# A change to a kernel

A Trainium2 kernel in raw Bass. Each change is traced through the code before it is run; then its result is given, and at the end why.

## The inputs

From the reference program:

~~~python
D_MODEL = 1024
BATCH = 1
SEQ = 256
DEPTH = 2
CHUNK = 64
Q_BLOCK = 128
PLE_DIM = 256
MLA_HEADS = 4
MLA_NOPE = 64
MLA_ROPE = 32
MLA_V = 64
MLA_Q_RANK = 192
MLA_KV_RANK = 128
ROPE_THETA = 10000.0
DIFF_HEADS = 4
DIFF_QK = 64
DIFF_V = 2 * DIFF_QK
SB_HEADS = 4
SB_D = 64
REL_BUCKETS = 32
REL_MAX_DIST = 128
N_EXPERTS = 16
N_GROUPS = 4
EXPERTS_PER_GROUP = N_EXPERTS // N_GROUPS
TOP_K = 2
D_EXPERT = 512
MLA_IN = MLA_Q_RANK + MLA_KV_RANK + MLA_ROPE
DIFF_IN = 2 * DIFF_HEADS * 2 * DIFF_QK + DIFF_HEADS * DIFF_V
SB_IN = 3 * SB_HEADS * SB_D
D_IN = MLA_IN + DIFF_IN + SB_IN
D_MIX = MLA_HEADS * MLA_V + DIFF_HEADS * DIFF_V + SB_HEADS * SB_D
DEEPNORM_ALPHA = (2 * DEPTH) ** 0.25
DEEPNORM_BETA = (8 * DEPTH) ** -0.25
EPS = 1e-5
NEG_INF = -1e30
GLA_HEADS = 4
GLA_DK = 128
GLA_DV = 128
GLA_QK = GLA_HEADS * GLA_DK
GLA_V = GLA_HEADS * GLA_DV
GLA_GATE_RANK = 16
GLA_GATE_NORM = 16.0
GLA_CHUNK = 64
GMLP_GROUPS = 4
GMLP_GROUP_CH = 128
GMLP_CHUNK = 128
MOBA_HEADS = 4
def setup_inputs(seed=0):
    out = dict(first_inputs(seed))
    for name, value in second_inputs(seed + 1).items():
        if name != "x":
            out[name + "_2"] = value
    return out
def setup_inputs(seed=0):
    import zlib
    import numpy as np
    out = dict(_drawn_inputs(seed))
    spreads = {}
    factors = {'mla_q_norm': 8.0,
     'mla_kv_norm': 4.767,
     'w_gate_up_2': 2.763,
     'b_gate_2': 7.772,
     'gla_norm_w_2': 27.333,
     'gmlp_ln_g_2': 51.629,
     'gmlp_ln_b_2': 48.596,
     'gmlp_b_s_2': 2.992}
    for name, (base, spread) in spreads.items():
        noise = np.random.default_rng([zlib.crc32(name.encode()), seed]).standard_normal(out[name].shape)
        drawn = base * np.exp(spread * noise) if base else spread * noise
        out[name] = __import__('jax').numpy.asarray(drawn.astype(out[name].dtype))
    for name, factor in factors.items():
        out[name] = (out[name] * factor).astype(out[name].dtype)
    return out
~~~

## The kernel

This version passes the check below. Parts that the changes do not touch are left out, as marked.

~~~python
from contextlib import ExitStack
import numpy as np
import concourse.mybir as mybir
F32 = mybir.dt.float32
F32R = mybir.dt.float32r
I32 = mybir.dt.int32
ALU = mybir.AluOpType
ACT = mybir.ActivationFunctionType
AX = mybir.AxisListType
P = 128
S = 256
NT = S // P
# ... lines 13 to 28 left out
C_IDENT, C_TRI, C_ONES, C_SBKEEP, C_SBNEG, C_CAUSAL, C_CHUNK, C_SCAN, C_COL, C_RANK, C_SWAP, C_IOTA = (
# ... lines 30 to 33 left out
def constants():
# ... lines 35 to 43 left out
    scan = np.ones(256, np.float32)
# ... lines 45 to 105 left out
        for i in range(3):
            for half in range(2):
                pair(f"branch gate {i}{half}", w, GL + i * D + 512 * half)
            for half in range(2):
                add(f"branch {i}{half}", a["w_branch_2"][l, i], 0, 4, 512 * half, 512)
        for i in range(4):
            rows(f"w_out {i}", a["w_out_2"][l], 256 * i)
        cols("ff1 0", a["w_ff1_2"][l], 0)
        for i in range(16):
            if i + 1 < 16:
                cols(f"ff1 {i + 1}", a["w_ff1_2"][l], 256 * (i + 1))
            rows(f"ff2 {i}", a["w_ff2_2"][l], 256 * i)
    return plan
def add_experts(plan, a, l):
    for e in range(N_EXP + 1):
        for i in range(2 if e < N_EXP else 0):
            for n in ("gate", "up"):
                w = a["w_" + n][l, e][:, 256 * i:256 * i + 256]
                plan.append((f"{n} {e} {i} {l}", w.rearrange("(k p) n -> p k n", p=P), KD, 256))
        for half in range(2 if e > 0 else 0):
            w = a["w_down"][l, e - 1][:, 512 * half:512 * half + 512]
            plan.append((f"down {e - 1} {half} {l}", w.rearrange("(k p) n -> p k n", p=P), 4, 512))
class Signals:
    def __init__(self, make):
        self.make, self.sems, self.value = make, {}, {}
        self.restart()
    def restart(self, counted=False):
        self.count, self.counted = {}, counted
    def sem(self, name):
        if name not in self.sems:
            self.sems[name] = self.make(name)
        return self.sems[name]
    def mark(self, name, *label, by=1):
        self.count[name] = self.count.get(name, 0) + by
        if label:
            self.value[name, label] = self.count[name]
        return self.sem(name), by
    def landing(self, name, *label):
        return self.mark(name, *label, by=16)
    def also(self, name, *label):
        self.value[name, label] = self.count[name]
    def at(self, name, *label):
        return self.sem(name), self.value[name, label] if self.counted else 1
    def now(self, name):
        return self.sem(name), self.count.get(name, 0)
class Banks:
    def __init__(self, signals):
        self.signals, self.first = signals, {}
        self.restart()
    def restart(self):
        self.turn, self.former = 0, [()] * 8
    def hold(self, pe, label, banks, by):
        for sig, old in sorted({f for b in banks for f in self.former[b]}):
            pe.wait_ge(*self.signals.at(sig, old))
        for b in banks:
            self.former[b] = tuple((sig, label) for sig in by.split())
        self.first[label] = banks[0]
        return banks[0]
    def take(self, pe, label, by, n=1, among=8):
        b = self.turn % among
        if b + n > among:
# ... lines 167 to 172 stand in the diff
    def same(self, *_, **__):
        return self
    wait_ge = then_inc = dma_start = matmul = transpose = activation = tensor_tensor = tensor_scalar = same
    scalar_tensor_tensor = tensor_copy = tensor_reduce = tensor_tensor_scan = reciprocal = memset = affine_select = same
def take_steps(steps, n):
    for _ in range(n):
        next(steps, None)
def build(nc, a, out):
    with ExitStack() as ctx:
        def sb(name, shape, dt=F32):
            return ctx.enter_context(nc.sbuf_tensor(name, shape, dt))
        sig = Signals(lambda name: ctx.enter_context(nc.semaphore(name)))
        banks = Banks(sig)
        UNIT = 2048
        NRAW, NSPLIT = 3, 3
        raw = sb("weights_raw", [P, NRAW, UNIT])
        w_hi = sb("weights_hi", [P, NSPLIT, UNIT], F32R)
        w_lo = sb("weights_lo", [P, NSPLIT, UNIT], F32R)
        pslot = sb("params", [P, UNIT])
        const = sb("const", [P, N_CONST])
        h = sb("h", [P, NT, D])
        hT = (sb("hT_hi", [P, KD, S], F32R), sb("hT_lo", [P, KD, S], F32R))
        junk = sb("junk", [P, D])
        rope_tab = sb("rope_tab", [P, 4, S])
        bias8 = sb("bias8", [P, 4, 384])
        small = sb("small", [P, 256])
        ARENA = 13568
        arena = sb("arena", [P, ARENA])
        opa = (sb("opa_hi", [P, KD, S], F32R), sb("opa_lo", [P, KD, S], F32R))
        opb = (sb("opb_hi", [P, 4, S], F32R), sb("opb_lo", [P, 4, S], F32R))
        one_hot, gT = sb("one_hot", [16, 16], F32R), sb("slot_T", [16, S], F32R)
        y_e = (sb("expert_rows_hi", [P, 512], F32R), sb("expert_rows_lo", [P, 512], F32R))
        rw_s = (sb("rw_hi", [P, KD, 16], F32R), sb("rw_lo", [P, KD, 16], F32R))
        lr_s = rw_s
        posq_i = sb("posq_i", [P, NT], I32)
        relb = sb("relb", [P, 32, 4])
        b1cols = sb("b1cols", [P, DEPTH, 4])
        b2cols = sb("b2cols", [P, DEPTH, 5])
        lam = sb("lam", [P, DEPTH, 4])
        rb_row = sb("rb_row", [P, 16])
        flags = sb("second_pass_flags", [P, DEPTH], I32)
        PS = ctx.enter_context(nc.psum_tensor("PS", [P, 8, 512], F32))
        ident = const[:, C_IDENT:C_IDENT + P]
        tri, ones = const[:, C_TRI:C_TRI + P], const[:, C_ONES:C_ONES + P]
        before = const[:, C_SBKEEP:C_SBKEEP + P]
        chunk_mask = const[0:64, C_CHUNK:C_CHUNK + 64]
        swap32 = const[0:32, C_SWAP:C_SWAP + 32]
        col = lambda i: const[:, C_COL + i:C_COL + i + 1]
        cos1, sin1, cos2, sin2 = (rope_tab[:, i, :] for i in range(4))
        def mem(start, n):
            assert start + n <= ARENA
            return arena[:, start:start + n]
        def acc(t):
            return PS[:, 4 + 2 * t:6 + 2 * t, :].rearrange("p b n -> p (b n)")
        def two_banks(b, n=4):
            return PS[:, b:b + 2, :].rearrange("p b n -> p (b n)").rearrange("p (h s) -> p h s", h=n)
        def one_bank(b, n):
            return PS[:, b, :].rearrange("p (h s) -> p h s", h=n)
        def at_k(pair, k, c0, c1):
            return pair[0][:, k, c0:c1], pair[1][:, k, c0:c1]
        plan = weight_plan(a)
        place = {name: u for u, (name, *_) in enumerate(plan)}
        assert len(place) == len(plan)
        class Unit:
            def __init__(self, u):
                self.u, (self.name, _, self.k, self.n) = u, plan[u]
                size = self.k * self.n
                self.raw, d = u % NRAW, u % NSPLIT
                self.x = raw[:, self.raw, 0:size]
                self.flat = w_hi[:, d, 0:size], w_lo[:, d, 0:size]
                self.pair = tuple(v.rearrange("p (k n) -> p k n", k=self.k) for v in self.flat)
                self.halves = (0, size // 2), (size // 2, size)
        units = [Unit(u) for u in range(len(plan))]
        class Feed:
            def __init__(self, engine, part):
                self.engine, self.part, self.used, self.made = engine, part, 0, 0
            def __call__(self, *names):
                for name in names:
                    assert units[self.used].name == name, (units[self.used].name, name)
                    while self.made < min(self.used + NSPLIT, len(units)):
                        self.part(self.engine, units[self.made])
                        self.made += 1
                    self.used += 1
        def load_unit(sp, u):
            if u.u >= NRAW:
                sp.wait_ge(*sig.at("w_lo", u.u - NRAW, 1))
            sp.dma_start(u.x.rearrange("p (k n) -> p k n", k=u.k), plan[u.u][1]).then_inc(
                *sig.landing(f"raw{u.raw}_loaded", u.u))
        def split_scalar(act, u):
            act.wait_ge(*sig.at(f"raw{u.raw}_loaded", u.u))
            if u.u >= NSPLIT:
                act.wait_ge(*sig.at("ps", units[u.u - NSPLIT].name))
            for i, (c, e) in enumerate(u.halves):
                act.activation(u.flat[0][:, c:e], u.x[:, c:e], ACT.Copy).then_inc(*sig.mark("w_hi", u.u, i))
        def split_vector(dve, u):
            for i, (c, e) in enumerate(u.halves):
                dve.wait_ge(*sig.at("w_hi", u.u, i))
                dve.tensor_tensor(u.flat[1][:, c:e], u.x[:, c:e], u.flat[0][:, c:e].bitcast(F32),
                                  ALU.subtract).then_inc(*sig.mark("w_lo", u.u, i))
        def use(pe, name):
            u = units[place[name]]
            pe.wait_ge(*sig.at("w_hi", u.u, 1))
            return u
        def lo_ready(pe, u):
            pe.wait_ge(*sig.at("w_lo", u.u, 1))
        def weights_still(pe, o, u, w, x, start, stop, fresh):
            pe.matmul(o, w[0], x[0], start=start, stop=False)
            pe.matmul(o, w[0], x[1], start=False, stop=False)
            if fresh:
                lo_ready(pe, u)
            return pe.matmul(o, w[1], x[0], start=False, stop=stop)
        def rows_still(pe, o, u, x, w, start, stop, fresh):
            pe.matmul(o, x[0], w[0], start=start, stop=False)
            if fresh:
                lo_ready(pe, u)
            pe.matmul(o, x[0], w[1], start=False, stop=False)
            return pe.matmul(o, x[1], w[0], start=False, stop=stop)
        def product3(pe, o, x, y, start, stop):
# ... lines 291 to 296 stand in the diff
        def project_T(pe, names, x, by, KC=KD, among=8):
            for name in names:
                u = use(pe, name)
                b = banks.take(pe, name, by, among=among)
                for j in range(u.n // P):
                    for k in range(KC):
                        last = weights_still(pe, PS[:, b, j * S:(j + 1) * S], u, at_k(u.pair, k, j * P, (j + 1) * P),
                                             at_k(x, k, 0, S), k == 0, k == KC - 1, j == k == 0)
                last.then_inc(*sig.mark("ps", name))
        def project_T_wide(pe, names, x, by, KC=KD, among=8):
            for name in names:
                u = use(pe, name)
                for c in range(2):
                    b = banks.take(pe, f"{name} c{c}", by, among=among)
                    for j in range(2):
                        w0 = (2 * c + j) * P
                        for k in range(KC):
                            last = weights_still(pe, PS[:, b, j * S:(j + 1) * S], u, at_k(u.pair, k, w0, w0 + P),
                                                 at_k(x, k, 0, S), k == 0, k == KC - 1, c == j == k == 0)
                    last.then_inc(*sig.mark("ps", f"{name} c{c}"))
                sig.also("ps", name)
        def project_rows(pe, label, names, n, x, by, among=8):
            b = [banks.take(pe, f"{label} t{t}", by, among=among) for t in range(NT)]
            k0 = 0
            for name in names:
                u = use(pe, name)
                for t in range(NT):
                    for k in range(u.k):
                        kk = k0 + k
                        last = rows_still(pe, PS[:, b[t], 0:n], u, at_k(x, kk, t * P, (t + 1) * P), at_k(u.pair, k, 0, n),
                                          kk == 0, kk == KD - 1, t == k == 0)
                    if t == 0 and name == names[-1]:
                        last.then_inc(*sig.mark("ps", f"{label} t0"))
                last.then_inc(*sig.mark("ps", name))
                k0 += u.k
            sig.also("ps", f"{label} t1")
        def accumulate_rows(pe, names, x, k_of, label, first, final, ready=(), turns=False):
            if first:
                for t in range(NT):
                    banks.hold(pe, f"{label} t{t}", (4 + 2 * t, 5 + 2 * t), "dve_took")
            groups = [(n,) for n in names[:-2]] + [names[-2:]] if turns else [(n,) for n in names]
            begun = not first
            for group in groups:
                for t in range(NT):
                    kk = k_of
                    for i, name in enumerate(group):
                        u = units[place[name]]
                        if t == 0:
                            use(pe, name)
                            if i < len(ready):
                                pe.wait_ge(*ready[i])
                        sp = final and name == names[-1]
                        for half in range(2):
                            for k in range(u.k):
                                last = rows_still(pe, PS[:, 4 + 2 * t + half, :], u,
                                                  at_k(x, kk + k, t * P, (t + 1) * P),
                                                  at_k(u.pair, k, 512 * half, 512 * half + 512), not begun and k == 0,
                                                  sp and k == u.k - 1, t == half == k == 0)
                        kk += u.k
                        if t == NT - 1:
                            last.then_inc(*sig.mark("ps", name))
                        elif sp:
                            last.then_inc(*sig.mark("ps", f"{label} t0"))
# ... lines 360 to 367 stand in the diff
                    for j in range(4):
                        k = half * 4 + j
                        last = transpose(pe, PS[:, b, j * P:(j + 1) * P], h[:, t, k * P:(k + 1) * P])
                    last.then_inc(*sig.mark("ps", f"{label} T{t}{half}"))
        def turn_probs(pe, label, source, base, ok):
            pe.wait_ge(*ok)
            for hd in range(4):
                if hd in (0, 2):
                    banks.hold(pe, f"{label} turn{hd // 2}", (base + hd, base + hd + 1), "act_took" if hd == 0 else "dve_took")
                for s_ in range(3):
                    last = transpose(pe, PS[:, base + hd, s_ * P:(s_ + 1) * P], source[:, hd, s_ * P:(s_ + 1) * P])
                if hd in (1, 3):
                    last.then_inc(*sig.mark("ps", f"{label} turn{hd // 2}"))
        def values_T(pe, o, v, w, hd):
            pe.matmul(o[:, 0:S], v[:, 0, hd, :], w[:, hd, 0:S], start=True, stop=False)
            return pe.matmul(o[:, P:S], v[:, 1, hd, :], w[:, hd, S:384], start=False, stop=True)
        def seg(t):
            return (0, P) if t == 0 else (P, S)
        def score_view(b, t):
            nb = 1 if t == 0 else 2
            return PS[:, b:b + nb, :].rearrange("p b n -> p (b n)").rearrange("p (h n) -> p h n", h=4)
        def scores(pe, label, t, kq, among=8):
            n = seg(t)[1]
            b = banks.take(pe, label, "act_took", n=1 if t == 0 else 2, among=among)
            for hd in range(4):
                q, k = kq(hd, t, n)
                last = pe.matmul(score_view(b, t)[:, hd, :], q, k, start=True, stop=True)
            last.then_inc(*sig.mark("ps", label))
        def project_takes(e, feed, names, who, put):
            for i, name in enumerate(names):
                feed(name)
                if put is not None:
                    e.wait_ge(*sig.at("ps", name))
                    put(PS[:, banks.of(name), :].rearrange("p (j s) -> p j s", j=2), 2 * i).then_inc(*sig.mark(who, name))
        def rows_takes(e, feed, label, names, who, put):
            feed(*names)
            if put is not None:
                for t in range(NT):
                    e.wait_ge(*sig.at("ps", f"{label} t{t}"))
                    put(PS[:, banks.of(f"{label} t{t}"), :], t).then_inc(*sig.mark(who, f"{label} t{t}"))
        def hi_part(act, hi, view):
            return act.activation(hi, view, ACT.Copy)
        def lo_part(dve, lo, view, hi):
            return dve.tensor_tensor(lo, view, hi.bitcast(F32), ALU.subtract)
        def turned_slices(t, half):
            return slice(None), slice(half * 4, half * 4 + 4), slice(t * P, (t + 1) * P)
        def rows_to_T_scalar(act, label):
            for t in range(NT):
                for half in range(2):
                    name = f"{label} T{t}{half}"
                    act.wait_ge(*sig.at("ps", name))
                    hi_part(act, hT[0][turned_slices(t, half)], one_bank(banks.of(name), 4)).then_inc(*sig.mark("hT_hi", name))
        def rows_to_T_vector(dve, label):
            for t in range(NT):
                for half in range(2):
                    name, sl = f"{label} T{t}{half}", turned_slices(t, half)
                    dve.wait_ge(*sig.at("hT_hi", name))
                    lo_part(dve, hT[1][sl], one_bank(banks.of(name), 4), hT[0][sl]).then_inc(*sig.mark("dve_took", name))
        gained = mem(6144, NT * D).rearrange("p (t d) -> p t d", t=NT)
        stat = [small[:, 8 * t:8 * t + 8] for t in range(NT)]
# ... lines 428 to 481 left out
        def turn_takes(e, label, base, i, dst, put):
            e.wait_ge(*sig.at("ps", f"{label} turn{i}"))
# ... lines 484 to 633 left out
            return sqkT[64 * (hd % 2):64 * (hd % 2) + 64, hd // 2, :]
        def sb_k(hd):
            return sqkT[64 * (hd % 2):64 * (hd % 2) + 64, 2 + hd // 2, :]
        def half_rows(b, hd):
            return PS[64 * (hd % 2):64 * (hd % 2) + 64, b, (hd // 2) * S:(hd // 2 + 1) * S]
        def tensor_block1(pe, l):
            L = lambda *names: tuple(f"{n} {l}" for n in names)
            n_ = lambda name: f"{name} {l}"
            taker = "act_took" if l == 0 else "dve_took"
            pe.wait_ge(*(sig.at("xT_dve", 1) if l == 0 else sig.at("dve_took", f"ln2 {l - 1} T11")))
            project_T(pe, L("sb q", "sb k"), hT, "act_took")
            project_rows(pe, n_("sb v"), L("sb v"), 256, hT, taker)
            project_rows(pe, n_("mla 0"), L("mla 0"), 256, hT, "act_took")
            u = use(pe, n_("mla 1"))
            b = banks.take(pe, n_("mla 1 c"), "act_took")
            for t in range(NT):
                for k in range(KD):
                    last = rows_still(pe, PS[:, b, t * 64:t * 64 + 64], u, at_k(hT, k, t * P, (t + 1) * P),
                                      at_k(u.pair, k, 0, 64), k == 0, k == KD - 1, t == k == 0)
            last.then_inc(*sig.mark("ps", n_("mla 1 c")))
            b = banks.take(pe, n_("mla 1 r"), "act_took")
            for k in range(KD):
                last = weights_still(pe, PS[0:32, b, 0:S], u, at_k(u.pair, k, 64, 96), at_k(hT, k, 0, S), k == 0,
                                     k == KD - 1, False)
            last.then_inc(*sig.mark("ps", n_("mla 1")))
            sig.also("ps", n_("mla 1 r"))
            if l == 0:
                pe.wait_ge(*sig.at("tables_in", "all"))
            pe.wait_ge(*sig.at("act_took", n_("mla 1 r")))
            b = banks.take(pe, n_("kr swap"), "dve_took")
            pe.matmul(PS[64:96, b, 0:S], swap32, kraw, start=True, stop=True).then_inc(*sig.mark("ps", n_("kr swap")))
            project_T(pe, L("diff q0"), hT, taker)
            for t in range(NT):
                pe.wait_ge(*sig.at("mla_dve", n_(f"rows {t}")))
                b = banks.take(pe, n_(f"crow T{t}"), "act_took")
                transpose(pe, PS[:, b, 0:P], crow[:, t, 0:P])
                transpose(pe, PS[0:64, b, P:2 * P], crow[:, t, P:Q_RANK])
                transpose(pe, PS[:, b, 2 * P:3 * P], crow[:, t, Q_RANK:]).then_inc(*sig.mark("ps", n_(f"crow T{t}")))
            pe.wait_ge(*sig.at("mla_pool", n_("up weights")))
            pe.wait_ge(*sig.at("act_took", n_("crow T1")))
            b = banks.take(pe, n_("mla qv"), "act_took dve_took", n=2)
            for hd in range(4):
                qv = two_banks(b)[:, hd, :]
                pe.matmul(qv, su_q[:, 0, hd, :], cqT[:, 0, :], start=True, stop=False)
                last = pe.matmul(qv, su_q[0:64, 1, hd, :], cqT[0:64, 1, :], start=False, stop=True)
            last.then_inc(*sig.mark("ps", n_("mla qv")))
            b = banks.take(pe, n_("mla k"), "act_took")
            for c in range(2):
                last = pe.matmul(PS[:, b, c * S:(c + 1) * S], su_kn[:, 2 * c:2 * c + 2, :].rearrange("p h n -> p (h n)"),
                                 ckvT, start=True, stop=True)
            last.then_inc(*sig.mark("ps", n_("mla k")))
            b = banks.take(pe, n_("mla v"), "act_took")
            for t in range(NT):
                last = pe.matmul(PS[:, b, t * S:(t + 1) * S], ckvT[:, t * P:(t + 1) * P],
                                 su_vn.rearrange("p h n -> p (h n)"), start=True, stop=True)
            last.then_inc(*sig.mark("ps", n_("mla v")))
            for taken in ("sb q", "sb k"):
                pe.wait_ge(*sig.at("act_took", n_(taken)))
            banks.hold(pe, n_("sb z"), (0, 1, 2, 3), "act_took")
            for hd in range(4):
                pe.matmul(PS[:, hd, 0:S], sb_k(hd)[:, 0:P], sb_q(hd), start=True, stop=True)
                last = pe.matmul(PS[:, hd, S:384], sb_k(hd)[:, P:S], sb_q(hd)[:, P:S], start=True, stop=True)
# ... lines 696 to 701 stand in the diff
                pe.matmul(PS[:, 4 + hd, P:S], ones, sp_[:, hd, S:384], start=False, stop=True)
                last = pe.matmul(PS[:, 4 + hd, S:384], tri, sp_[:, hd, S:384], start=True, stop=True)
            last.then_inc(*sig.mark("ps", n_("sb later")))
            project_T(pe, L("diff k0"), hT, "act_took")
            b = banks.take(pe, n_("sb y"), "act_took dve_took")
            pe.wait_ge(*sig.at("sb_act", n_("weights")))
            pe.wait_ge(*sig.at(taker, n_("sb v") + " t1"))
            for hd in range(4):
                last = values_T(pe, half_rows(b, hd), sv, z, hd)
            last.then_inc(*sig.mark("ps", n_("sb y")))
            pe.wait_ge(*sig.at("act_took", n_("mla v")))
            pe.wait_ge(*sig.at("mla_dve", n_("q rope")))
            for t in range(NT):
                scores(pe, n_(f"mla s{t}"), t, lambda hd, t, n: (qf[0:96, hd, t * P:(t + 1) * P], kf[0:96, hd, 0:n]))
            project_T(pe, L("diff k1"), hT, "act_took")
            turn_probs(pe, n_("mla"), M1, 4, sig.at("mla_dve", n_("mla s1") + " probs"))
            project_rows(pe, n_("diff v"), L("diff v0", "diff v1"), 512, hT, taker)
            b = banks.take(pe, n_("mla y"), "act_took dve_took", among=4)
            pe.wait_ge(*sig.at("act_took", n_("mla") + " turn0"))
            pe.wait_ge(*sig.at("dve_took", n_("mla") + " turn1"))
            for hd in range(4):
                last = values_T(pe, half_rows(b, hd), mv, MT, hd)
            last.then_inc(*sig.mark("ps", n_("mla y")))
            pe.wait_ge(*sig.at("dve_took", n_("sb y")))
            accumulate_rows(pe, L("w_o 3"), opa, 6, n_("ln1"), True, False)
            pe.wait_ge(*sig.at("dve_took", n_("mla y")))
            accumulate_rows(pe, L("w_o 0"), opa, 0, n_("ln1"), False, False)
            for taken in (n_("diff q0"), n_("diff q1"), n_("diff v") + " t1"):
                pe.wait_ge(*sig.at(taker, taken))
            for taken in ("diff k0", "diff k1"):
                pe.wait_ge(*sig.at("act_took", n_(taken)))
            for t in range(NT):
                for m in range(2):
# ... lines 735 to 740 stand in the diff
            for t in range(NT):
                b = banks.take(pe, n_(f"diff o{t}"), "act_took", among=4)
                for hd in range(4):
                    o = one_bank(b, 4)[:, hd, :]
                    last = pe.matmul(o, AT[:, hd, t * P:(t + 1) * P], dv[:, 0, hd, :], start=True, stop=t == 0)
# ... lines 746 to 751 stand in the diff
                for hd in range(4):
                    last = transpose(pe, PS[:, b, hd * P:(hd + 1) * P], orow1[:, t, hd, :])
                last.then_inc(*sig.mark("ps", n_(f"diff y{t}")))
            pe.wait_ge(*sig.at("diff_dve", n_("y lo 1")))
            accumulate_rows(pe, L("w_o 1", "w_o 2"), opa, 2, n_("ln1"), False, True)
            pe.wait_ge(*sig.at("ple_dve", n_("p")))
            u = use(pe, n_("ple proj"))
            for half in range(2):
                for t in range(NT):
                    b = banks.take(pe, n_(f"ple proj {half}{t}"), "act_took", among=4)
                    for k in range(2):
                        last = rows_still(pe, PS[:, b, :], u, at_k(opb, k, t * P, (t + 1) * P),
                                          at_k(u.pair, k, 512 * half, 512 * half + 512), k == 0, k == 1, half == t == k == 0)
                    last.then_inc(*sig.mark("ps", n_(f"ple proj {half}{t}")))
            sig.also("ps", n_("ple proj"))
            rows_to_T(pe, n_("ln1"))
        def scalar_block1(act, feed, tables, l):
            L = lambda *names: tuple(f"{n} {l}" for n in names)
            n_ = lambda name: f"{name} {l}"
            copy = lambda o, i: act.activation(o, i, ACT.Copy)
            into = lambda dst: lambda view, c: copy(dst[:, c:c + 2, :], view)
            mine = lambda put: put if l == 0 else None
            project_takes(act, feed, L("sb q"), "act_took", into(sqkT))
            project_takes(act, feed, L("sb k"), "act_took", into(sqkT[:, 2:4, :]))
            take_steps(tables, 1)
            rows_takes(act, feed, n_("sb v"), L("sb v"), "act_took", mine(
                lambda view, t: copy(sv[:, t, :, :], view[:, 0:256].rearrange("p (h d) -> p h d", h=4))))
            take_steps(tables, 2)
            rows_takes(act, feed, n_("mla 0"), L("mla 0"), "act_took", lambda view, t: copy(crow[:, t, 0:256], view[:, 0:256]))
            feed(n_("mla 1"))
            act.wait_ge(*sig.at("ps", n_("mla 1 c")))
            copy(crow[:, :, 256:320], PS[:, banks.of(n_("mla 1 c")), 0:128].rearrange("p (t n) -> p t n", t=NT)).then_inc(
                *sig.mark("act_took", n_("mla 1 c")))
            if l == 0:
                act.wait_ge(*sig.at("small_in", "all"))
                act.wait_ge(*sig.at("tables_in", "all"))
                hi_part(act, one_hot[:, :], const[0:16, C_IDENT:C_IDENT + 16])
                hi_part(act, rw_s[0][:, :, :], rw[:, :, :]).then_inc(*sig.mark("rw_act", 0))
            act.wait_ge(*sig.at("ps", n_("mla 1 r")))
            copy(kraw, PS[0:32, banks.of(n_("mla 1 r")), 0:S]).then_inc(*sig.mark("act_took", n_("mla 1 r")))
            if l == 0:
                act.wait_ge(*sig.at("tab_dve", "lambdas"))
            act.wait_ge(*sig.now("act_took"))
            for t in range(NT):
                squares(act, crow[:, t, 0:Q_RANK], ms[:, 2 * t:2 * t + 1])
                squares(act, crow[:, t, Q_RANK:], ms[:, 2 * t + 1:2 * t + 2], n_("mla squares"))
            project_takes(act, feed, L("diff q0"), "act_took", mine(into(dqT)))
            g = b1cols[:, l, :]
            for t in range(NT):
                act.wait_ge(*sig.at("ps", n_(f"crow T{t}")))
                b, s = banks.of(n_(f"crow T{t}")), slice(t * P, (t + 1) * P)
                act.activation(cqT[:, 0, s], PS[:, b, 0:P], ACT.Copy, scale=g[:, 0:1])
                act.activation(cqT[0:64, 1, s], PS[0:64, b, P:2 * P], ACT.Copy, scale=g[0:64, 1:2])
                act.activation(ckvT[:, s], PS[:, b, 2 * P:3 * P], ACT.Copy, scale=g[:, 2:3]).then_inc(
                    *sig.mark("act_took", n_(f"crow T{t}")))
            act.wait_ge(*sig.at("ps", n_("mla qv")))
            copy(qf[0:64, :, :], two_banks(banks.of(n_("mla qv")))[0:64, :, :]).then_inc(*sig.mark("act_took", n_("mla qv")))
            act.wait_ge(*sig.at("ps", n_("mla k")))
            kview = PS[:, banks.of(n_("mla k")), :].rearrange("p (c s) -> p c s", c=2)
            k4 = kf.rearrange("p (c j) s -> p c j s", j=2)
# ... lines 812 to 1027 left out
        def tensor_experts(pe, l):
# ... lines 1029 to 1049 left out
            pe.matmul(PS[:, b, 16:32], ones, pick1[:, 0, :], start=False, stop=True)
            pe.matmul(PS[:, b, 32:48], ones, pick1[:, 0, :], start=True, stop=False)
            pe.matmul(PS[:, b, 32:48], ones, pick1[:, 1, :], start=False, stop=True).then_inc(*sig.mark("ps", n_("counts")))
# ... lines 1053 to 1092 left out
            def turn_hidden(e_):
                b = banks.take(pe, n_(f"turn {e_}"), "dve_took", among=4)
# ... lines 1095 to 1097 left out
                last.then_inc(*sig.mark("ps", n_(f"turn {e_}")))
            def down(e_, half):
# ... lines 1100 to 1102 left out
                if half == 0:
                    pe.wait_ge(*sig.at("dve_took", n_(f"turn {e_}")))
# ... lines 1105 to 1108 left out
            def add_to_tokens(e_, half):
# ... lines 1110 to 1112 left out
                for t in range(NT):
# ... lines 1114 to 1116 left out
                    if t == 0 and half == 1 and e_ == N_EXP - 1:
                        last.then_inc(*sig.mark("ps", n_("ln2") + " t0"))
# ... lines 1119 to 1121 left out
            banks.turn = 0
            for t in range(NT):
                banks.hold(pe, n_("ln2") + f" t{t}", (4 + 2 * t, 5 + 2 * t), "dve_took")
# ... lines 1125 to 1140 left out
            sig.also("ps", n_("ln2") + " t1")
            pe.wait_ge(*sig.at("route_dve", n_("flag")))
        def scalar_experts(act, feed, l):
# ... lines 1144 to 1175 left out
            def turn_hidden(e_):
                act.wait_ge(*sig.at("ps", n_(f"turn {e_}")))
                hi_part(act, hid_e[0][:, :, :], one_bank(banks.of(n_(f"turn {e_}")), 4)).then_inc(
                    *sig.mark("moe_act", n_(f"turn {e_}")))
# ... lines 1180 to 1254 left out
        def vector_experts(dve, feed, l):
# ... lines 1256 to 1297 left out
            def turn_hidden(e_):
                name = n_(f"turn {e_}")
# ... lines 1300 to 1349 left out
        def tensor_again(pe, l):
# ... lines 1351 to 1360 left out
            for e_ in range(N_EXP):
# ... lines 1362 to 1373 left out
                last.then_inc(*sig.mark(c, f"turn {e_}"))
                pe.wait_ge(*sig.at(v, f"turn {e_}"))
# ... lines 1376 to 1389 left out
        def vector_again(dve, l):
            c, e = f"again{l}_dve", f"again{l}_pe"
            for t in range(NT):
                dve.wait_ge(*sig.at("ps", f"ln2 {l} t{t}"))
# ... lines 1394 to 1397 left out
            for e_ in range(N_EXP):
# ... lines 1399 to 1402 left out
                dve.wait_ge(*sig.at(e, f"turn {e_}"))
                dve.tensor_copy(again_hT.rearrange("p t k s -> p t (k s)"), PS[:, 0:2, :]).then_inc(*sig.mark(c, f"turn {e_}"))
# ... lines 1405 to 1448 left out
        def tensor_block2(pe, l):
            L = lambda *names: tuple(f"{n} {l}" for n in names)
            n_ = lambda name: f"{name} {l}"
            pe.wait_ge(*sig.at("dve_took", "ln2 1 T11" if l == 0 else "ln2b 0 T11"))
# ... lines 1453 to 1549 left out
            rows_to_T(pe, n_("ln1b"))
            banks.turn = 0
# ... lines 1552 to 1561 left out
            if l + 1 < DEPTH:
                rows_to_T(pe, n_("ln2b"))
# ... lines 1564 to 1827 left out
        def up_params(sp, l):
            wq = a["mla_w_uq"][l].rearrange("r (h n) -> r h n", h=4)
            if l:
                sp.wait_ge(*sig.at("norm_dve", f"ln2 {l - 1} new1"))
            param(sp, f"up {l}", (su_q[:, 0, :, 0:96], wq[0:P, :, :]), (su_q[0:64, 1, :, 0:96], wq[P:Q_RANK, :, :]),
                  (pslot[:, 1024:1536], a["mla_w_ukv"][l]))
        def norm_params(sp, label, g, b):
            param(sp, label, (pslot[:, 0:D], g.partition_broadcast(P)), (pslot[:, D:2 * D], b.partition_broadcast(P)))
        def before_unit(sp, name, l):
            if name == ("diff q0" if l else "mla 0"):
                up_params(sp, l)
            if name == "w_o 0":
                sp.wait_ge(*sig.at("ps", f"mla v {l}"))
                sp.wait_ge(*sig.at("mla_pool", f"up weights {l}"))
                norm_params(sp, f"ln1 {l}", a["ln1_g"][l], a["ln1_b"][l])
                sp.wait_ge(*sig.at("ps", f"mla s1 {l}"))
                sp.dma_start(pT, a["pT"][l].rearrange("(k p) s -> p k s", p=P)).then_inc(*sig.landing("p_in", l))
            if name == "ple gate 10":
                sp.wait_ge(*sig.at("norm_dve", f"ln1 {l} new1"))
                norm_params(sp, f"ln2 {l}", a["ln2_g"][l], a["ln2_b"][l])
            if name == "gla k1":
                sp.wait_ge(*sig.at("norm_dve", "ln2 1 new1" if l == 0 else "ln2b 0 new1"))
                param(sp, f"lr {l}", (lr_up, a["w_gate_up_2"][l]),
                      (lr_raw, a["w_in_2"][l][:, GLR:GLR + 16].rearrange("(k p) n -> p k n", p=P)))
            if name == "gmlp v0":
                sp.wait_ge(*sig.at("ps", f"gate pre {l}"))
                sp.wait_ge(*sig.at("lr_dve", l))
                param(sp, f"gmlp {l}", (sg_g, a["gmlp_ln_g_2"][l].partition_broadcast(P)),
                      (sg_b, a["gmlp_ln_b_2"][l].partition_broadcast(P)),
                      (sg_ws, a["gmlp_w_sT"][l].rearrange("g s t -> s g t")),
                      (pslot[:, 1536:2048], a["gmlp_b_s_2"][l].rearrange("g t -> (g t)").partition_broadcast(P)))
            if name == "w_out 0":
                sp.wait_ge(*sig.at("dve_took", f"gmlp vs {l}"))
                norm_params(sp, f"ln1b {l}", a["ln1_g_2"][l], a["ln1_b_2"][l])
            if name == "ff1 4":
                sp.wait_ge(*sig.at("norm_dve", f"ln1b {l} new1"))
                norm_params(sp, f"ln2b {l}", a["ln2_g_2"][l], a["ln2_b_2"][l])
        def sync_program(sp):
            x_in(sp)
            first, ends = NRAW, [place["sb q 1"] + NRAW, place["gla q0 0"] + NRAW]
            for u in units[0:first]:
                load_unit(sp, u)
            tables_sync(sp)
            for l, end in enumerate(ends):
                for u in units[first:end]:
                    before_unit(sp, u.name[:-2], int(u.name[-1]))
                    load_unit(sp, u)
                first = end
                sp.wait_ge(*sig.at("route_dve", f"flag {l}"))
                yield
                sync_again(sp, l)
                yield
            for u in units[first:]:
                before_unit(sp, u.name[:-2], int(u.name[-1]))
                load_unit(sp, u)
            for t in range(NT):
                sp.wait_ge(*sig.at("norm_dve", f"ln2b {DEPTH - 1} new{t}"))
                sp.dma_start(out[0, t * P:(t + 1) * P, :], h[:, t, :]).then_inc(*sig.landing("out_stored", "all"))
            sp.wait_ge(*sig.at("out_stored", "all"))
            yield
        def tensor_program(pe):
            for l in range(DEPTH):
                tensor_block1(pe, l)
                tensor_experts(pe, l)
# ... lines 1892 to 1898 stand in the diff
        def scalar_program(act):
            feed, tables = Feed(act, split_scalar), tables_scalar(act)
            for i in range(2):
                act.wait_ge(*sig.at("x_in", "all"))
                hi_part(act, hT[0][:, 4 * i:4 * i + 4, :], x_raw[:, 4 * i:4 * i + 4, :]).then_inc(*sig.mark("xT_act", i))
            for l in range(DEPTH):
                scalar_block1(act, feed, tables, l)
                scalar_experts(act, feed, l)
                yield
                scalar_again(act, l)
                yield
                norm_scalar(act, f"ln2 {l}")
                rows_to_T_scalar(act, f"ln2 {l}")
            for l in range(DEPTH):
                scalar_block2(act, feed, l)
            yield
        def vector_program(dve):
            feed, tables = Feed(dve, split_vector), tables_vector(dve)
            for i in range(2):
                dve.wait_ge(*sig.at("xT_act", i))
                lo_part(dve, hT[1][:, 4 * i:4 * i + 4, :], x_raw[:, 4 * i:4 * i + 4, :],
                        hT[0][:, 4 * i:4 * i + 4, :]).then_inc(*sig.mark("xT_dve", i))
            for l in range(DEPTH):
                vector_block1(dve, feed, tables, l)
                vector_experts(dve, feed, l)
                dve.wait_ge(*sig.at("route_dve", f"flag {l}"))
                yield
                vector_again(dve, l)
                yield
                norm_vector(dve, f"ln2 {l}", 1.0)
                rows_to_T_vector(dve, f"ln2 {l}")
            for l in range(DEPTH):
                vector_block2(dve, feed, l)
            yield
        def gpsimd_program(pool):
            tables = tables_gpsimd(pool)
            for l in range(DEPTH):
                gpsimd_block1(pool, tables, l)
                gpsimd_experts(pool, l)
                yield
                gpsimd_again(pool, l)
                yield
                norm_gpsimd(pool, f"ln2 {l}")
            for l in range(DEPTH):
                gpsimd_block2(pool, l)
            yield
        def run(sync, scalar, gpsimd, vector, tensor, on_flag):
            programs = (sync_program(sync), scalar_program(scalar), gpsimd_program(gpsimd), vector_program(vector),
                        tensor_program(tensor))
            for part in range(2 * DEPTH + 1):
                if part % 2:
                    on_flag(part // 2, programs)
                else:
                    for program in programs:
                        next(program)
        def rehearse_part(l, programs):
            for program in programs:
                next(program)
        def part_on_flag(l, programs):
            value = nc.values_load(flags[0:1, l:l + 1], engines=ENGINES, min_val=0, max_val=1)
# ... lines 1959 to 1962 left out
        run(*(Rehearsal() for _ in range(5)), rehearse_part)
        sig.restart(counted=True)
# ... lines 1965 to 1988 left out
~~~

## The check

Each version is built for the chip and then run in the instruction-level simulator with its race detector on. The run must end, and the outputs must be finite and agree with the reference within bounds. A version can fail by a data race, a semaphore race, a deadlock, NaN or inf, wrong values, a read of memory that it has not written, or a refusal by the build. The simulator fills memory that was never written with NaN and refuses most reads of bytes that still belong to an earlier tile. The race detector takes semaphore waits and drains, with what follows from them, as order. Queue order serves between TensorE's matmuls and transposes, except in the row-tile case below; on another engine it does not order a compute instruction's write after an earlier compute instruction's read, whatever the distance. It also counts as data races, when nothing orders them, two engines on one PSUM bank and 32-partition quadrant, reads included; two matmuls from different row tiles of one tiling mode into one bank and quadrant; and two Pool instructions in which different Q7 cores both read or both write the same 16 partitions, the cores being counted from each operand's start partition. A wait on an engine's compute instruction covers its earlier compute instructions. Most reads of SBUF or PSUM bytes last written under another tensor's name are refused, padding included.

## Change 1, to the kernel above

~~~diff
--- before.py
+++ after.py
@@ -167,6 +167,9 @@
             b = 0
         self.turn = b + n
         return self.hold(pe, label, list(range(b, b + n)), by)
+    def wait_free(self, pe, bank):
+        for sig, label in sorted({f for f in self.former[bank] if f}):
+            pe.wait_ge(*self.signals.at(sig, label))
     def of(self, label):
         return self.first.get(label, 0)
 class Rehearsal:
@@ -291,6 +294,10 @@
             pe.matmul(o, x[0], y[0], start=start, stop=False)
             pe.matmul(o, x[0], y[1], start=False, stop=False)
             return pe.matmul(o, x[1], y[0], start=False, stop=stop)
+        def keep_clock(pe, bank, n):
+            banks.wait_free(pe, bank)
+            for _ in range(n):
+                pe.matmul(PS[:, bank, 0:P], tri, ones, start=True, stop=True)
         def transpose(pe, o, i):
             n = i.shape[0]
             return pe.transpose(o, i, const[0:n, C_IDENT:C_IDENT + n])
@@ -360,8 +367,9 @@
                 k_of, begun = kk, True
             if final:
                 sig.also("ps", f"{label} t1")
-        def rows_to_T(pe, label):
-            for t in range(NT):
+        def rows_to_T(pe, label, first=0):
+            for t in range(NT):
+                keep_clock(pe, banks.turn % 4, 8 if t else first)
                 pe.wait_ge(*sig.at("norm_dve", f"{label} new{t}"))
                 for half in range(2):
                     b = banks.hold(pe, f"{label} T{t}{half}", (4 + 2 * t + half,), "dve_took")
@@ -696,6 +704,7 @@
             last.then_inc(*sig.mark("ps", n_("sb z")))
             project_T(pe, L("diff q1"), hT, taker)
             banks.hold(pe, n_("sb later"), (4, 5, 6, 7), "dve_took")
+            keep_clock(pe, 4, 24)
             pe.wait_ge(*sig.at("sb_dve", n_("softplus")))
             for hd in range(4):
                 pe.matmul(PS[:, 4 + hd, 0:S], tri, sp_[:, hd, 0:S], start=True, stop=False)
@@ -735,6 +744,7 @@
                     scores(pe, n_(f"diff s{t}{m}"), t,
                            lambda hd, t, n, m=m: (dqT[64 * m:64 * m + 64, hd, t * P:(t + 1) * P],
                                                   dkT[64 * m:64 * m + 64, hd, 0:n]), among=4)
+            keep_clock(pe, banks.turn % 4, 40)
             turn_probs(pe, n_("diff"), A1, 0, sig.at("diff_dve", n_("probs 1")))
             pe.wait_ge(*sig.at("act_took", n_("diff") + " turn0"))
             pe.wait_ge(*sig.at("dve_took", n_("diff") + " turn1"))
@@ -746,6 +756,7 @@
                     if t == 1:
                         last = pe.matmul(o, AT[:, hd, S:384], dv[:, 1, hd, :], start=False, stop=True)
                 last.then_inc(*sig.mark("ps", n_(f"diff o{t}")))
+            keep_clock(pe, banks.turn % 4, 14)
             pe.wait_ge(*sig.at("diff_dve", n_("rows")))
             for t in range(NT):
                 b = banks.take(pe, n_(f"diff y{t}"), "act_took", among=4)
@@ -1892,7 +1903,7 @@
                 yield
                 tensor_again(pe, l)
                 yield
-                rows_to_T(pe, f"ln2 {l}")
+                rows_to_T(pe, f"ln2 {l}", 8)
             for l in range(DEPTH):
                 tensor_block2(pe, l)
             yield
~~~

### Trace

**Step 1. The hunks.**
- `Banks.wait_free`: waits on the takers in `former[bank]` and records no new holder.
- `keep_clock(pe, bank, n)`: `wait_free`, then `n` matmuls `tri`×`ones` into `PS[:, bank, 0:P]`, with no increment.
- `rows_to_T`: `keep_clock(banks.turn % 4, 8 if t else first)` before each `norm_dve` wait.
- `keep_clock(pe, 4, 24)` after the hold of "sb later".
- `keep_clock(banks.turn % 4, 40)` after the diff scores.
- `keep_clock(banks.turn % 4, 14)` after "diff o".
- `rows_to_T(pe, f"ln2 {l}", 8)`.

**Step 2. Operands.** `tri` and `ones` are fp32 SBUF slices of `const`, 128×128, and the output is 128 fp32 columns of one bank. `tri` is already a stationary operand in "sb later", and fp32 SBUF tiles already stream there. `const` is covered by `pe.wait_ge(*sig.at("tables_in", "all"))` at l = 0, ahead of every call. Each filler sets `start=True`. The Trainium skill, "PSUM — Partial Sum Buffer", states that such a matmul clears the written-bits of its whole bank and only that bank. The question at each site is therefore whether the bank holds an open group or unread data.

**Step 3. Can `wait_free` deadlock?** It waits on the same `(sig, label)` pairs that the next `hold` of that bank waits on, only earlier. This is safe if the taker needs no TensorE instruction issued after the wait. It is checked per site below.

**Step 4. `keep_clock(pe, 4, 24)`.** `banks.hold(pe, n_("sb later"), (4, 5, 6, 7), "dve_took")` has just run. It waited for the old takers of 4 to 7, then set `former[4] = (("dve_took", "sb later l"),)`. `wait_free(pe, 4)` runs next and reads this new entry, so it emits `pe.wait_ge(*at("dve_took", "sb later l"))`.

Does that label resolve at build? In the rehearsal `at` returns 1. In the counted pass it returns `value["dve_took", ("sb later l",)]`. The passing code already looks this value up at the next hold of banks 4 to 7, for example `turn_probs(pe, n_("mla"), M1, 4, ...)` or a `take` before it. The key exists, so the build raises nothing.

**Step 5. Who raises that count?** By the convention of `by`, the mark `dve_took` "sb later l" is made when VectorE has read banks 4 to 7. Printed takers show the pattern: `e.wait_ge(*sig.at("ps", name))`, then `put(...).then_inc(*sig.mark(who, name))`. The VectorE lines for "sb later" are left out. The producer is printed: `last.then_inc(*sig.mark("ps", n_("sb later")))` sits on the last `tri` matmul, which comes after `keep_clock` in the TensorE program.

The order at l = 0 is:
1. TensorE waits for `dve_took` ≥ value("sb later 0").
2. That increment frees banks 4 to 7, so it must follow VectorE's read of the "sb later" result. Otherwise the passing code's next hold would guard nothing.
3. That read needs `ps` ≥ value("sb later 0").
4. That increment comes from a matmul queued behind the wait in item 1.

Can another increment meet the count? Every `dve_took` mark on VectorE adds 1 in its program order, so the value is reached only by that instruction, and later marks stand behind it in the same queue. Can `ps` be raised by anyone else? All `ps` marks are on TensorE instructions, and the fillers carry none. The cycle is closed: TensorE stops in layer 0 before its first filler matmul, and VectorE stops at its wait on `ps` for "sb later 0".

**Step 6. Is anything changed earlier?** This is the first `keep_clock` in TensorE program order, since `rows_to_T` and the diff sites come later in `tensor_block1`. Everything issued before the wait is the passing program unchanged. The deadlock is the first event that differs.

**Step 7. Turn counter, for the later sites.** At l = 0: sb q 0, sb k 1, sb v 2 and 3, mla 0 4 and 5, mla 1 c 6, mla 1 r 7, kr swap 0, diff q0 1, crow T 2 and 3, mla qv 4 and 5, mla k 6, mla v 7, diff q1 0, diff k0 1, sb y 2, mla s0 3, mla s1 4 and 5, diff k1 6, diff v 7 and 0, mla y 1, leaving turn = 2. The diff scores with `among=4` take s00 2, s01 3, s10 0 and 1, s11 2 and 3, leaving turn = 4.

**Step 8. `keep_clock(…, 40)`.** The bank is 4 % 4 = 0, with `former[0] = ("act_took", "diff s10")`. Its `ps` mark was already issued, so the wait can be met, and it orders the fillers after ScalarE's read. The open "ln1" group lies in banks 4 to 7 and keeps its bits. The transposes of `turn_probs` into bank 0 follow in TensorE order. One open point is that "diff s10" matmuls use 64-row tiles, but the `act_took` wait follows their completion. This site is sound.

**Step 9. `keep_clock(…, 14)`.** "diff o0" takes bank 0 and "diff o1" bank 1, so turn = 2. `former[2]` is `("dve_took", "diff turn1")`, which TensorE already waited on before the "diff o" loop. "diff y0" takes bank 2 afterwards and overwrites it. No unread data is lost.

**Step 10. `rows_to_T` for "ln1".** "diff y" takes 2 and 3, and "ple proj" takes 0, 1, 2, 3, leaving turn = 4, bank 0. At t = 0, `n = 0`, but `wait_free` still waits on `("act_took", "ple proj 00")`, whose matmuls are issued. Whether ScalarE reaches that copy without "ln1 T" transposes depends on lines left out. At t = 1 eight fillers write bank 0 after that wait, while the transposes use banks 4 to 7.

**Step 11. `rows_to_T` for "ln2", "ln1b", "ln2b".** The turn and the `former` entries come from left-out expert and block-2 code. `vector_again` reads `PS[:, 0:2, :]` under its own signals. The deciding lines are not printed, and none of these sites is reached.

**Step 12. Weighing.** The certain fault is in steps 4 and 5. `wait_free` is called after the hold has replaced `former[4]`, so TensorE waits for the consumer of matmuls it has not yet issued. This happens on every schedule, in layer 0, ahead of all other new instructions. The undecided points in steps 10 and 11 lie later and would not be met. The label lookup resolves, so a refusal at build is unlikely. The forecast is a deadlock at the wait on `dve_took` "sb later 0".

Verdict before the run: it deadlocks (chance of passing: 2 in 100).

### Result

The version deadlocked.

~~~text
DeadlockException: Deadlock detected!
simulate(): machine quiescent with 58 timeline(s) still parked — deadlock:
  core 0 I-1285: parked on SemWait { wait: SyncWait { sync_type: semaphore, id: 116, ant_name: Some("tab_dve"), wait_mode: sem_ge_imm, wait_value: Some(75), wait_reg: None }, receive_overhead_ns: 35 }
  core 0 I-1670: parked on SemWait { wait: SyncWait { sync_type: semaphore, id: 108, ant_name: Some("ps"), wait_mode: sem_ge_imm, wait_value: Some(18), wait_reg: None }, receive_overhead_ns: 7 }
[cut]
~~~

## Trying a fix

Steps 4 and 5 found this fault. I-1670, parked on `ps` at 18, fits their stalled consumers; I-1285 waits on `tab_dve` at 75, and the rest is cut. A repair can read `former[4]` before its replacement; the other `keep_clock` calls already precede their holds.

~~~diff
--- before.py
+++ after.py
@@ -704,6 +704,6 @@
             last.then_inc(*sig.mark("ps", n_("sb z")))
             project_T(pe, L("diff q1"), hT, taker)
+            keep_clock(pe, 4, 24)
             banks.hold(pe, n_("sb later"), (4, 5, 6, 7), "dve_took")
-            keep_clock(pe, 4, 24)
             pe.wait_ge(*sig.at("sb_dve", n_("softplus")))
             for hd in range(4):
~~~

The fillers now wait for the former takers of bank 4, which the hold requires anyway, and no group is open there. The hold then waits for banks 5 to 7 and registers "sb later". No semaphore count changes. The remaining risk is hidden code: ScalarE's place for "ple proj 00" before "ln1", and the holders and readers of the bank chosen at "ln2", "ln1b" and "ln2b". Matching program orders make a pass likely. Chance of passing: 86 in 100.

The patched version passed the check.

The pass confirms the cause: once the fillers stand above the hold, the cycle is gone. The patch cures it, keeps all 24 fillers and makes TensorE wait for nothing new: `wait_free` now emits a wait on the same holders of bank 4 that `hold` waits on next. Dropping `wait_free` at this one site, below the hold, would also serve. The `rows_to_T` sites passed only in this run, none tested alone, and the patched version was not run on a chip.

## Why change 1 failed

The rule comes from the code: `Banks.hold` first waits on the old takers and then overwrites `former[b]`, while `wait_free` waits on whatever `former[bank]` holds at that moment. Before the change, in the printed code, only `hold` read the table, always ahead of its own overwrite, so no label was waited on before its matmuls were issued. The cycle is in the emitted waits, so a chip would hang too (not run).

The trace in hindsight. Step 4 decided it by reading `former[4]` after the hold, and step 5 closed the cycle. The bank sequence of step 7 and the turns of steps 8 to 10 recount as written. Step 5 rested on left-out VectorE lines; the wait on `ps` ≥ 18 now supports it, since "sb later 0" is the 18th `ps` mark and "diff q1 0" the 17th. The trace did not count that value. Step 4's claim that the label resolves is confirmed, since the build succeeded. Steps 10 and 11 left the `rows_to_T` sites open on left-out lines. The patched version keeps those sites and those of steps 8 and 9 unchanged, and it passes the check with them.

To carry over. When a new helper waits on a bookkeeping table of bank holders, check at each call whether `hold` or `take` has already replaced the entry. If it has, and the work under the new label is not yet issued, the engine waits for the consumer of that work and never reaches it. Once that work has been issued, as at the sites of steps 8 and 9, the same wait can be met if the taker needs no TensorE instruction issued after the wait.
